# A change to a kernel

A Trainium2 kernel in Tile. Each change is traced through the code before it is run; then its result is given, and at the end why.

## The inputs

From the reference program:

~~~python
D_MODEL = 1024
BATCH = 1
SEQ = 512
DEPTH = 1
D_MIX = D_MODEL
CONV_W = D_MIX // 4
LRU_W = (D_MIX - CONV_W) // 2
GLA_V = D_MIX - CONV_W - LRU_W
CONV_K = 31
LRU_CONV_K = 4
LRU_BLOCKS = 6
LRU_BW = LRU_W // LRU_BLOCKS
LRU_C = 8.0
GLA_HEADS = 4
GLA_DV = GLA_V // GLA_HEADS
GLA_DK = GLA_DV // 2
GLA_RANK = 16
GLA_TAU = 16.0
GLA_CHUNK = 64
IN_WIDTH = 2 * CONV_W + 2 * LRU_W + 2 * GLA_HEADS * GLA_DK + GLA_V + GLA_RANK + GLA_V
N_GROUPS = 4
EXPERTS_PER_GROUP = 4
TOP_K = 2
D_EXPERT = D_MODEL // 2
EPS = 1e-6
DEPTH_2 = 2
GRID_W = 64
NA_HEADS = 8
NA_HEAD_DIM = 64
NA_WIN_ROWS = 8
NA_WIN_COLS = 16
NA_QCOL_BLOCK = NA_WIN_COLS
NA_KCOL_BLOCK = 2 * NA_WIN_COLS
SW_HEADS = 8
SW_KV_HEADS = 2
SW_HEAD_DIM = 64
SW_WINDOW = 128
SW_BLOCK = 128
REL_BUCKETS = 32
REL_MAX_DIST = 128
D_FF = 2816
N_BRANCHES = 2
NEG = -1e30
NA_WIDTH = NA_HEADS * NA_HEAD_DIM
SW_Q_WIDTH = SW_HEADS * SW_HEAD_DIM
SW_KV_WIDTH = SW_KV_HEADS * SW_HEAD_DIM
_drawn_inputs = setup_inputs
def setup_inputs(seed=0):
    out = dict(first_inputs(seed))
    for name, value in second_inputs(seed + 1).items():
        if name != "x":
            out[name + "_2"] = value
    return out
def setup_inputs(seed=0):
    import zlib
    import numpy as np
    out = dict(_drawn_inputs(seed))
    spreads = {}
    factors = {'g_mix': 6.214,
     'conv_dw_b': 7.455,
     'conv_ln_g': 8.0,
     'conv_ln_b': 8.0,
     'lru_conv_b': 6.082,
     'lru_b_a': 8.0,
     'lru_b_i': 8.0,
     'gla_b_gate': 8.0,
     'gla_norm_g': 8.0,
     'g_ffn': 5.124,
     'b_route_group': 8.0,
     'b_route_expert': 8.0,
     'mix_norm_2': 4.49,
     'b_gate_2': 8.0,
     'na_q_norm_2': 8.0,
     'na_k_norm_2': 8.0,
     'na_rpb_2': 5.418,
     'sw_q_norm_2': 8.0,
     'sw_k_norm_2': 8.0,
     'sw_sink_2': 8.0,
     't5_rel_table_2': 8.0}
    for name, (base, spread) in spreads.items():
        noise = np.random.default_rng([zlib.crc32(name.encode()), seed]).standard_normal(out[name].shape)
        drawn = base * np.exp(spread * noise) if base else spread * noise
        out[name] = __import__('jax').numpy.asarray(drawn.astype(out[name].dtype))
    for name, factor in factors.items():
        out[name] = (out[name] * factor).astype(out[name].dtype)
    return out
~~~

## The kernel

This version passes the check below. Parts that the changes do not touch are left out, as marked.

~~~python
import itertools
import math
from contextlib import ExitStack
import numpy as np
import concourse.bacc as bacc
import concourse.bass as bass
import concourse.tile as tile
from concourse import mybir
from concourse.bass_utils import run_bass_kernel_spmd
F32 = mybir.dt.float32
F32R = mybir.dt.float32r
I32 = mybir.dt.int32
AF = mybir.ActivationFunctionType
OP = mybir.AluOpType
AX = mybir.AxisListType
PSUM = bass.MemoryType.PSUM
DRAM = bass.MemoryType.DRAM
EPS = 1e-6
NEG = -1e30
P = 128
S = 512
D = 1024
KT = D // P
MT, MR, MB = 23, 4, 4
ORDER = "c0 q1 v l0 q0 r1 c1 r2 r2 r1 g r0 w l2 l1 r0 k w o"
NL = 3
FF = 22
FH = 11
def _ap(a, off, dims):
    return bass.AP(tensor=a.tensor, offset=a.offset + off, ap=[list(d) for d in dims])
class K:
    def __init__(self, ctx, tc, A):
        self.tc, self.nc, self.A = tc, tc.nc, A
        pool = lambda name, bufs, **kw: ctx.enter_context(tc.tile_pool(name=name, bufs=bufs, **kw))
# ... lines 35 to 42 left out
        self.ident = self.const([P, P], "ident")
        nc.gpsimd.memset(self.ident, 0.0)
        nc.gpsimd.affine_select(self.ident, self.ident, pattern=[[1, P]], compare_op=OP.not_equal,
                                fill=1.0, base=0, channel_multiplier=-1)
# ... lines 47 to 54 left out
    def nm(self, s):
        self.n += 1
        return f"{s}{self.n}"
    def const(self, shape, name, dt=F32):
        return self.cpool.tile(shape, dt, name=name, tag=name)
    def phase(self, ctx, name, tiles, raws=0):
        self.tpool = ctx.enter_context(self.tc.tile_pool(name=name, bufs=1, reuse_waits="tile"))
        self.tbufs, self.raws, self.nraw = tiles, raws, 0
        return self.tpool
    def t(self, dt=F32, name="t"):
        return self.tpool.tile([P, 512], dt, name=self.nm(name), tag="t", bufs=self.tbufs)
    def after(self, *ins):
        ctx = ExitStack()
        for i in ins:
            ctx.enter_context(self.tc.issue_after(i.ins))
        return ctx
    def xt(self, dt=F32):
        return self.xpool.tile([P, 512], dt, name=self.nm("x"), tag="x", bufs=13)
    def small(self, shape, name, dt=F32, bufs=4):
        return self.spool.tile(shape, dt, name=self.nm(name), tag=name, bufs=bufs)
    PS = {"mm": 2, "s": 2, "pt": 2, "o": 2}
    live = {}
    def free(self, tag, n=1):
        self.live[tag] -= n
    def ps(self, tag, held=False):
        if held:
            self.live[tag] = self.live.get(tag, 0) + 1
        return self.pspool.tile([P, 512], F32, name=self.nm(tag), tag=tag, bufs=self.PS[tag])
    def weights(self, src, width=2048):
        return self.convert(self.raw(src, width), width)
    def convert(self, raw, width=2048):
        nc = self.nc
        hi = self.wpool.tile([P, 2048], F32R, name=self.nm("hi"), tag="hi", bufs=3)
        lo = self.wpool.tile([P, 2048], F32R, name=self.nm("lo"), tag="lo", bufs=3)
        nc.scalar.copy(hi[:, :width], raw[:, :width])
        nc.vector.tensor_tensor(lo[:, :width], raw[:, :width], hi[:, :width].bitcast(F32), op=OP.subtract)
        return hi, lo
    def raw(self, src, width=2048):
        n = self.nraw % (3 + self.raws)
        self.nraw += 1
        pool, bufs = (self.wpool, 3) if n < 3 else (self.tpool, self.raws)
        raw = pool.tile([P, 2048], F32, name=self.nm("raw"), tag="raw", bufs=bufs)
        self.nc.sync.dma_start(raw[:, :width], src)
        return raw
    def mm3(self, out, lhs, rhs, first, last):
        mm = self.nc.tensor.matmul
        mm(out, lhsT=lhs[0], rhs=rhs[0], start=first, stop=False)
        mm(out, lhsT=lhs[0], rhs=rhs[1], start=False, stop=False)
        mm(out, lhsT=lhs[1], rhs=rhs[0], start=False, stop=last)
# ... lines 104 to 128 left out
class Interleave:
    def __init__(self, k):
        self.k, self.now, self.chains, self.fills = k, 0.0, [], []
    def chain(self, gen):
        self.chains.append([self.now, None, gen])
    def fill(self, gen):
        self.fills.append(gen)
    def _step(self, c):
        try:
            v = next(c[2])
        except StopIteration:
            self.chains.remove(c)
            return
        if isinstance(v[0], str):
            c[1] = v
        else:
            self.now += v[0]
            c[0], c[1] = self.now + v[1], None
# ... lines 147 to 166 left out
    def _idle(self, ok):
        later = [c[0] for c in self.chains if ok(c)]
        assert later, "chains wait for one another's banks"
        self.now = max(self.now + 0.1, min(later))
def block2(k, x, l, out=None, first=None):
    nc, A = k.nc, k.A
    def norm_operands(g, first=None):
        hi, lo, squares = [], [], []
        ssum = None
# ... lines 176 to 190 left out
    def spread(y):
        ps = k.ps("pt")
        for t in range(4):
            nc.tensor.matmul(ps[:, P * t:P * t + P], lhsT=y[:, t:t + 1].to_broadcast([P, P]), rhs=k.ident,
                             start=True, stop=True)
        r = k.t(name="r")
        nc.scalar.copy(r, ps)
        return r
    def first_scale(squares):
        ps = k.ps("pt")
# ... lines 201 to 215 left out
    def row_scale(ssum):
        ps = k.ps("pt")
        for t in range(4):
            nc.tensor.matmul(ps[:, t:t + 1], lhsT=ssum[:, P * t:P * t + P], rhs=k.ones_d, start=True, stop=True)
        y = k.inv_sqrt(ps[:, :4], 4, "rs")
        yield y
        yield spread(y)
    def ffn(pre, final, first=None):
        hi, lo, ssum = norm_operands(k.final_g2 if first else k.g2[pre][:, l], first)
        gu, dn = A[pre + "_gu"], A[pre + "_dn"]
# ... lines 226 to 228 left out
        def evacuate(pg, pu, hid):
            g, u = k.t(name="g"), k.t(name="u")
            nc.vector.tensor_tensor(g, pg, r, op=OP.mult)
            nc.scalar.activation(g, g, AF.Silu)
            nc.vector.tensor_tensor(u, pu, r, op=OP.mult)
            nc.gpsimd.tensor_tensor(u, u, g, op=OP.mult)
            h, o = k.t(F32R, "hh"), k.t(F32R, "hl")
            nc.scalar.copy(h, u)
            nc.vector.tensor_tensor(o, u, h.bitcast(F32), op=OP.subtract)
            hid.append((h, o))
# ... lines 239 to 275 left out
    per = lambda ap: ap.rearrange("p (g r c) -> p g r c", r=8, g=8)
    def head_norm(ps, tag, r, gain, natural, done):
        z = k.t(name="z")
        if natural:
# ... lines 280 to 287 left out
        ms = k.ps("pt", True)
# ... lines 289 to 294 left out
        ms = k.ps("pt", True)
# ... lines 296 to 301 left out
    def softmax_tail(p, lo, hi, nmx, sm, col):
        nc.scalar.activation(p[:, lo:hi], p[:, lo:hi], AF.Exp, bias=nmx[:, col:col + 1],
                             accum_out=sm[:, col:col + 1])
    def na_bias(h):
        raw = k.tpool.tile([P, 272], F32, name=k.nm("braw"), tag="braw", bufs=2)
        nc.gpsimd.dma_start(raw, k.na_src[l * 8 + h].rearrange("j r c n -> (j r c) n"))
        b = k.tpool.tile([P, 3, 4, 8, 8], F32, name=k.nm("bna"), tag="bna", bufs=2)
        for ty, off, order in ((0, 16, ((0, 4, 0),)), (1, 8, ((0, 1, 3), (1, 4, 0))), (2, 0, ((0, 4, 0),))):
            src = raw[:, off:off + 256].rearrange("p (r s c) -> p s r c", r=8, s=4)
            for s0, s1, g0 in order:
                m = k.na_mask[:, ty, s0:s1]
                nc.gpsimd.tensor_tensor(b[:, ty, s0:s1], src[:, g0:g0 + s1 - s0],
                                        m[:, :, None, :].to_broadcast([P, s1 - s0, 8, 8]), op=OP.add)
        return b.rearrange("p t s r c -> p t (s r c)")
    def transposed(grp, evac):
        pt = k.ps("pt", True)
        for a, src in enumerate(grp):
            nc.tensor.transpose(pt[:, P * a:P * a + P], src, k.ident)
        w = P * len(grp)
        pT = k.t(name="pT")
        (nc.scalar.copy if evac else nc.vector.tensor_copy)(pT[:, :w], pt[:, :w])
        k.free("pt")
        return pT
    def na_head(h, q, kk, vt, b, po, done):
        half = slice(64 * (h % 2), 64 * (h % 2) + 64)
        mx, sm = k.small([P, 4], "mx"), k.small([P, 4], "sm")
# ... lines 328 to 379 left out
    def split(ps, view=None):
        h, o = k.t(F32R, "oh"), k.t(F32R, "ol")
        if view is None:
            nc.scalar.copy(h, ps)
            nc.vector.tensor_tensor(o, ps, h.bitcast(F32), op=OP.subtract)
        else:
            src = nat(ps)
            nc.scalar.copy(per(h), src)
            nc.vector.tensor_tensor(per(o), src, per(h.bitcast(F32)), op=OP.subtract)
        return h, o
    def sw_head(hq, q, kk, vt, po, done):
        g = hq // 4
        half = slice(64 * g, 64 * g + 64)
        b = k.tpool.tile([P, 384], F32, name=k.nm("bsw"), tag="bsw", bufs=2)
# ... lines 394 to 432 left out
    def mix():
        hi, lo, ssum = norm_operands(k.g2["mix"][:, l])
        W = A["win2"]
# ... lines 436 to 439 left out
        def proj(blk, j):
            assert k.live.get("mm", 0) < k.PS["mm"]
            ps = k.ps("mm", True)
            for i in range(KT):
                c = slice((j * KT + i) * P, (j * KT + i + 1) * P)
                k.mm3(ps, (blk[0][:, c], blk[1][:, c]), (hi[i], lo[i]), i == 0, i == KT - 1)
                if i == 3:
                    yield 2.6
            st["ps"] = ps
            yield 2.6
        def heads(i, q, kk, vals, res, head, args, view):
            yield "o", 1
            po = k.ps("o", True)
            left = [2]
            def done():
                left[0] -= 1
                if not left[0]:
                    res[i] = split(po, view)
                    k.free("o")
            for a in args:
                yield from head(*a, po, done)
        def na_ready(i):
            if ("q", i) in st and ("k", i) in st:
                bias = [na_bias(h) for h in (2 * i, 2 * i + 1)]
                il.chain(heads(i, None, None, None, ona, na_head,
                               [(h, st["q", i], st["k", i], vt, b) for h, b in zip((2 * i, 2 * i + 1), bias)], None))
        def sw_ready(i):
            if ("sq", i) in st and "sk" in st and "sv" in st:
                il.chain(heads(i, None, None, None, osw, sw_head,
                               [(hq, st["sq", i], st["sk"], st["sv"]) for hq in (i, 4 + i)], "natural"))
        def put(key, ready):
            def done(z):
                st[key] = z
                ready()
            return done
        def sw_all():
            for i in range(4):
                if ("sq", i) in st and not st.get(("swd", i)) and "sk" in st and "sv" in st:
                    st["swd", i] = True
                    sw_ready(i)
        def values(vn):
            yield 0, 0.8
            yield "pt", 1
            pt = k.ps("pt", True)
            for n in range(4):
                nc.tensor.transpose(pt[:, P * n:P * n + P], vn[:, P * n:P * n + P], k.ident)
            vs = k.t(name="v")
            nc.scalar.copy(vs, pt)
            k.free("pt")
            st["sv"] = vs
            yield 0.5, 0.6
            sw_all()
# ... lines 492 to 562 left out
        def branch(blk, j, src):
            ps = k.ps("mm", True)
            for i in range(4):
                c = slice((4 * j + i) * P, (4 * j + i + 1) * P)
                k.mm3(ps, (blk[0][:, c], blk[1][:, c]), src[i], i == 0, i == 3)
            return ps
# ... lines 569 to 596 left out
def block2_consts(k, first):
# ... lines 598 to 628 left out
    ps = k.ps("pt")
# ... lines 630 to 632 left out
    line = k.dpool.tile([8, 512], F32, name="sw_vec", tag="sw_vec")
    nc.sync.dma_start(line, vec[:8])
    k.sw_src = k.dpool.tile([8, P, 384], F32, name="sw_src", tag="sw_src")
    nc.sync.dma_start(k.sw_src, _ap(line, 127, [[512, 8], [-1, P], [1, 384]]))
def na_windows(k):
    k.na_src = k.dpool.tile([16, 2, 8, 8, 272], F32, name="na_src", tag="na_src")
    for j in range(2):
        for c in range(8):
            k.nc.gpsimd.dma_start(k.na_src[:, j, :, c, :],
                                  _ap(k.A["na_rpb"], 255 - 8 * j - c, [[544, 16], [-32, 8], [1, 272]]))
class Block1:
    def __init__(self, k, ctx):
        self.k, self.nc, self.A = k, k.nc, k.A
        nc = self.nc
        self.vec = k.const([P, VEC_W], "vec")
        nc.scalar.dma_start(self.vec, self.A["vec"])
        self.v = {n: self.vec[:, a:a + w] for n, (a, w) in VEC.items()}
    def row(self, off, n):
        t = self.k.t(name="row")
        self.nc.gpsimd.dma_start(t[:, :n], _ap(self.A["rows"], off, [[0, P], [1, n]]))
        return t
    def mix(self):
        k, nc, A, v = self.k, self.nc, self.A, self.v
        with ExitStack() as ctx:
            self._mix(k.phase(ctx, "mix", 41))
            with self.k.tc.manual_schedule(engines={mybir.EngineType.PE}):
                self.out_project()
                self.route()
    def _mix(self, pool):
# ... lines 662 to 684 left out
        xT = []
# ... lines 686 to 693 left out
            pt = k.ps("pt")
# ... lines 695 to 700 left out
        for i in range(KT):
            if i < 3:
                raw = k.raw(A["ada0"][i])
            else:
                raw = k.wpool.tile([P, 2048], F32R, name=k.nm("ada"), tag=("hi", "lo")[i % 2], bufs=3).bitcast(F32)
# ... lines 706 to 720 left out
        hi, lo = [], []
# ... lines 722 to 732 left out
        def split2(z):
            h, o = k.t(F32R, "mh"), k.t(F32R, "ml")
            nc.scalar.mul(h, z, 0.5)
            nc.vector.scalar_tensor_tensor(o, z, 0.5, h.bitcast(F32), op0=OP.mult, op1=OP.subtract)
            return h, o
# ... lines 738 to 744 left out
        def taps(x, w, n, bias):
            u = k.t(name="u")
            nc.vector.tensor_scalar(u, x, w[:, n - 1:n], bias, op0=OP.mult, op1=OP.add)
            for d in range(n - 1, 0, -1):
                nc.vector.scalar_tensor_tensor(u[:, d:], x[:, :S - d], w[:, n - 1 - d:n - d], u[:, d:],
                                               op0=OP.mult, op1=OP.add)
            return u
        def conv_start(i, pv, pg):
            sg = k.t(name="sg")
            nc.scalar.activation(sg, pg, AF.Tanh, scale=0.5)
            nc.vector.scalar_tensor_tensor(sg, sg, 1.0, pv, op0=OP.add, op1=OP.mult)
            k.free("mm", 2)
            u = taps(sg, whalf[:, 31 * i:31 * i + 31], 31, v["conv_b"][:, i:i + 1])
            us.append(u)
            if len(us) == 2:
                il.chain(conv_norm())
# ... lines 761 to 763 left out
            pmn = k.ps("pt", True)
# ... lines 765 to 775 left out
            ps = k.ps("pt", True)
# ... lines 777 to 784 left out
            ps = k.ps("pt", True)
# ... lines 786 to 816 left out
        def lru_x(i, ps):
            x3 = k.t(name="x3")
            nc.scalar.copy(x3, ps)
            k.free("mm")
            xc = taps(x3, v["lru_cw"][:, 4 * i:4 * i + 4], 4, v["lru_cb"][:, i:i + 1])
            il.chain(lru(i, xc))
        def lru_y(i, ps):
            y, w, th = k.t(name="y"), k.t(name="w"), k.t(name="th")
            nc.scalar.activation(w, ps, AF.Square)
            nc.scalar.copy(y, ps)
            k.free("mm")
            nc.vector.tensor_scalar(w, w, 0.044715, 1.0, op0=OP.mult, op1=OP.add)
            nc.gpsimd.tensor_tensor(w, w, y, op=OP.mult)
            nc.scalar.activation(th, w, AF.Tanh, scale=math.sqrt(2.0 / math.pi))
            nc.vector.scalar_tensor_tensor(y, th, 1.0, y, op0=OP.add, op1=OP.mult)
            gy[i] = y
# ... lines 833 to 859 left out
        states = [pool.tile([P, 7, 192], F32, name=f"st{p}", tag=f"st{p}") for p in range(2)]
# ... lines 861 to 863 left out
        gmask = pool.tile([P, 512], F32, name="gmask", tag="gmask")
# ... lines 865 to 873 left out
        def gla_in(key, ps):
            t = k.t(name="qk")
            nc.scalar.copy(t, ps)
            k.free("mm")
            qk[key] = t
            if len(qk) == 4:
                il.chain(gla())
        def out_gate(t, ps):
            th, z = k.t(name="th"), k.t(name="z")
            nc.scalar.activation(th[:, :384], ps[:, :384], AF.Tanh, scale=0.5)
            nc.vector.scalar_tensor_tensor(z[:, :384], th[:, :384], 1.0, ps[:, :384], op0=OP.add, op1=OP.mult)
            k.free("mm")
            nc.gpsimd.tensor_tensor(z[:, :384], z[:, :384], norm_g[:, :384], op=OP.mult)
            sog[t] = z
        def gla():
# ... lines 889 to 892 left out
                ps = k.ps("pt", True)
# ... lines 894 to 945 left out
                pt = k.ps("pt", True)
# ... lines 947 to 1013 left out
            for i in range(3):
                yield "pt", 1
                pt = k.ps("pt", True)
                for t in range(4):
                    nc.tensor.transpose(pt[:, P * t:P * t + P], oo[t][:, P * i:P * i + P], k.ident)
                mixed[5 + i] = split2(pt)
                k.free("pt")
                yield 0.5, 0
        def mm_free():
            return k.live.get("mm", 0) < k.PS["mm"]
        def fm(blk, j):
            assert mm_free()
            ps = k.ps("mm", True)
            for i in range(KT):
                c = slice((j * KT + i) * P, (j * KT + i + 1) * P)
                k.mm3(ps, (blk[0][:, c], blk[1][:, c]), (hi[i], lo[i]), i == 0, i == KT - 1)
            return ps
        def tm(blks, t):
            assert mm_free()
            ps = k.ps("mm", True)
            for i in range(KT):
                wh, wl = blks[i // 4]
                c = slice((i % 4) * 384, (i % 4 + 1) * 384)
                tk = slice(P * t, P * t + P)
                k.mm3(ps[:, :384], (hi[i][:, tk], lo[i][:, tk]), (wh[:, c], wl[:, c]), i == 0, i == KT - 1)
            return ps
        W, WT = A["win_fm"], A["win_tm"]
        def conv(i):
            with k.after(*((last_a, last_v) if i else ())):
                blk = k.weights(W[i])
            pv = fm(blk, 0)
            yield 5.2
            pg = fm(blk, 1)
            conv_start(i, pv, pg)
            yield 5.2
        def qk_in(i):
            with k.after(last_a, last_v):
                blk = k.weights(W[2 + i])
            for j, n in enumerate("qk"):
                gla_in((n, i), fm(blk, j))
                yield 5.2
        def v_in():
            blks = [k.weights(WT[i], 1536) for i in range(2)]
            for t in range(4):
                ps = tm(blks, t)
                o = k.t(name="vt")
                nc.scalar.copy(o[:, :384], ps[:, :384])
                k.free("mm")
                vt.append(o)
                yield 3.9
        def lru_in(b):
            blk = k.weights(W[4 + b])
            for j in range(2):
                n = 2 * b + j
                (lru_y if n > 2 else lru_x)(n % 3, fm(blk, j))
                yield 5.2
        def gates():
            blks = [k.weights(WT[i], 1536) for i in range(2, 4)]
            for t in range(4):
                out_gate(t, tm(blks, t))
                yield 3.9
        with k.after(last_p):
            na_windows(k)
        def consts():
            block2_consts(k, self)
            yield 0
        self.rows, self.cact = {}, cact
        parts = {"c0": conv(0), "c1": conv(1), "q0": qk_in(0), "q1": qk_in(1), "v": v_in(), "l0": lru_in(0),
                 "l1": lru_in(1), "l2": lru_in(2), "g": gates(), "k": consts(), "w": self.router(), "o": self.out_first(mixed)}
        for i, n in enumerate(("gt1", "sh2", "g2")):
            parts[f"r{i}"] = self.ada_row(n)
        step = lambda g: (yield next(g))
        for n in ORDER.split():
            il.fill(parts[n] if ORDER.split().count(n) == 1 else step(parts[n]))
        il.run()
        self.mixed = mixed
    def ada_sum(self, ps, raw, kt, stop=True):
        self.nc.tensor.matmul(ps, lhsT=self.cact[:, kt:kt + 1].to_broadcast([P, P]), rhs=raw, start=kt == 0,
                              stop=stop and kt == KT - 1)
    def ada_row(self, name):
        k, nc, A = self.k, self.nc, self.A
        s = ("gt1", "sh2", "g2").index(name)
        self.rows[name] = []
        for h in range(2):
# ... lines 1098 to 1111 left out
    def gt2_row(self):
        k, nc, A = self.k, self.nc, self.A
        self.gt2 = [k.ps("s") for _ in range(2)]
        def load(n):
            raws = [k.t(name="ada") for _ in range(4)]
            for i, raw in enumerate(raws):
                nc.sync.dma_start(raw, A["ada1"][6 + n // 2, n % 2][:, 512 * i:512 * i + 512])
            return raws
# ... lines 1120 to 1124 left out
        for n in range(4):
            for i, raw in enumerate(raws.pop(0)):
                self.ada_sum(self.gt2[n // 2], raw, 4 * (n % 2) + i, False)
                if i == 3 and n < 2:
                    raws.append(load(n + 2))
                yield
            if n % 2:
                nc.tensor.matmul(self.gt2[n // 2], lhsT=k.ones[0:1, :], rhs=bias[n // 2][0:1], start=False, stop=True)
                yield
    def router(self):
        k, nc = self.k, self.nc
        line = k.dpool.tile([2, D], F32, name="row2", tag="row2")
        for j, n in enumerate(("g2", "sh2")):
            for h in range(2):
                nc.gpsimd.dma_start(line[j:j + 1, 512 * h:512 * h + 512], self.rows[n][h][0:1])
# ... lines 1140 to 1149 left out
        ps = k.ps("o", True)
# ... lines 1151 to 1154 left out
    def out_first(self, mixed):
        k = self.k
        self.out_blks = [k.weights(self.A["wout"][0, q]) for q in range(2)]
        self.out_ps = [k.ps("mm", True) for _ in range(2)]
        todo = list(range(KT))
        while todo:
            i = next((i for i in todo if mixed[i]), None)
            if i is None:
                yield None
                continue
            todo.remove(i)
            for t, ps in enumerate(self.out_ps):
                self.out_mm(ps, mixed[i], i, t, len(todo) == KT - 1, not todo)
            yield 1.3
        k.free("mm", 2)
    def out_mm(self, ps, z, i, t, first, last):
        tk, c = slice(P * t, P * t + P), slice((i % 4) * 512, (i % 4 + 1) * 512)
        self.k.mm3(ps, [a[:, tk] for a in z], [a[:, c] for a in self.out_blks[i // 4]], first, last)
    def out_project(self):
        k, nc, A, x, mixed, rows = self.k, self.nc, self.A, self.x, self.mixed, self.rows
        v = nc.vector
        ss = k.small([P, 8], "ss", bufs=2)
        self.hrows = k.dpool.tile([S, D], F32, name="moe_h", tag="moe_h")
# ... lines 1178 to 1181 left out
        def turned(t, h):
            pt = k.ps("pt")
            for i in range(4):
                nc.tensor.transpose(pt[:, P * i:P * i + P], x[t][h][:, P * i:P * i + P], k.ident)
            xT = k.t(name="hT")
            nc.scalar.copy(xT, pt)
            return xT
        def logits(t, h, xT):
            ps = pl[:, 80 * h + 20 * t:80 * h + 20 * t + 20]
            for i in range(4):
                nc.tensor.matmul(ps, lhsT=xT[:, P * i:P * i + P], rhs=self.wroute[:, 4 * h + i, :], start=i == 0,
                                 stop=i == 3)
            return ps
        def norm(t):
            s1 = k.small([P, 1], "s1")
            v.tensor_tensor(s1, ss[:, 2 * t:2 * t + 1], ss[:, 2 * t + 1:2 * t + 2], op=OP.add)
            return k.inv_sqrt(s1, 1, "r1", scale=1.0 / D)
        def store(t, h, z):
            nc.gpsimd.dma_start(self.hrows[P * t:P * t + P, 512 * h:512 * h + 512], z)
        todo, xT = [], []
        for n in range(9):
            h, t = divmod(n, 4)
            if n < 2:
                ps = self.out_ps[n]
            elif n < 8:
                if t == 0:
                    self.out_blks = [k.weights(A["wout"][h, q]) for q in range(2)]
                ps = k.ps("mm")
            for i in range(KT):
                if 1 < n < 8:
                    self.out_mm(ps, mixed[i], i, t, i == 0, i == KT - 1)
                elif n == 8 and i < 3:
                    next(self.spare)
                if n == 2 and i in (2, 4) or n > 2 and i == (2 if n < 8 else 1):
                    xT.append(turned(*todo[len(xT)]))
                if n == 2 and i in (5, 7) or n > 2 and i == (5 if n < 8 else 2):
                    prev = todo.pop(0)
                    pr = logits(*prev, xT.pop(0))
                    if prev[1]:
                        u = prev[0]
# ... lines 1222 to 1230 left out
            if n == 4:
                next(self.spare)
            if n == 5:
                self.ahead = [k.raw(A["moe"][0, b]) for b in range(3)]
# ... lines 1235 to 1242 left out
        for j in range(2):
            nc.scalar.activation(z[j], x[3][j], AF.Identity, scale=r)
        def last(j):
            for n, op in (("g2", OP.mult), ("sh2", OP.add)):
                (nc.gpsimd, v)[j].tensor_tensor(z[j], z[j], rows[n][j], op=op)
            store(3, j, z[j])
        self.last_rows = last
    def route(self):
        k, nc, A = self.k, self.nc, self.A
# ... lines 1252 to 1254 left out
        def spare(n):
            for _ in range(n):
                next(self.spare)
        sets = lg.rearrange("p t (g e) -> p (t g) e", e=4)
        one, other = (sets[:, :, None, :] if j else sets[:, :, :, None] for j in range(2))
        one, other = (a.to_broadcast([P, 20, 4, 4]) for a in (one, other))
        above, same = (k.t(name="set")[:, :320].rearrange("p (s a b) -> p s a b", a=4, b=4) for _ in range(2))
        place = k.small([P, 4, 5, 4], "place", bufs=1)
        v.tensor_tensor(same, other, one, op=OP.is_equal)
        v.tensor_tensor(above, other, one, op=OP.is_gt)
        v.tensor_tensor(same, same, self.earlier[:, None, :, :].to_broadcast([P, 20, 4, 4]), op=OP.mult)
        v.tensor_tensor(above, above, same, op=OP.add)
# ... lines 1267 to 1282 left out
        pr = k.ps("o")
        nc.tensor.matmul(pr[:, :80], lhsT=k.ones, rhs=prefix.rearrange("p t e -> p (t e)"), start=True, stop=False)
        nc.tensor.matmul(pr[:, :64], lhsT=self.before, rhs=an.rearrange("p t e -> p (t e)"), start=False, stop=True)
        self.last_rows(0)
        self.last_rows(1)
# ... lines 1288 to 1297 left out
        spare(1)
        self.index = self.tokens_of(self.rank)
        for _ in self.spare:
            pass
# ... lines 1302 to 1304 left out
        v.tensor_copy(self.most, mx)
        first = self.first[:, None, :].to_broadcast([P, 4, 16])
        v.tensor_tensor(tmp, eo, both(first), op=OP.mult)
        v.tensor_reduce(j8(self.ebase), tmp, axis=AX.X, op=OP.add)
        m = c8("m12")
# ... lines 1310 to 1331 left out
    def tokens_of(self, rank):
        k, nc = self.k, self.nc
        ps = k.ps("o")
        for j in range(2):
            sel = k.t(F32R, "sel")
            for t in range(4):
                c = slice(P * t, P * t + P)
                nc.vector.tensor_scalar(sel[:, c], self.slots, rank[:, 4 * j + t:4 * j + t + 1], None, op0=OP.is_equal)
                nc.tensor.matmul(ps[:, :16], lhsT=sel[:, c], rhs=self.teo[:, j, t, :],
                                 start=j == 0 and t == 0, stop=j == 1 and t == 3)
        idx = k.small([P, 16], "index", I32, bufs=4)
        nc.vector.tensor_copy(idx, ps[:, :16])
        return idx
    def gather(self, idx):
        k, nc = self.k, self.nc
        rows = k.tpool.tile([P, D], F32, name=k.nm("xg"), tag="rows", bufs=MB)
        nc.gpsimd.indirect_dma_start(out=rows, out_offset=None, in_=self.hrows,
                                     in_offset=bass.IndirectOffsetOnAxis(ap=idx, axis=0))
        return rows
    def turn(self, rows):
        k, nc = self.k, self.nc
        xe = []
        for g in range(2):
            pt = k.ps("pt")
            for i in range(4):
                nc.tensor.transpose(pt[:, P * i:P * i + P], rows[:, 512 * g + P * i:512 * g + P * i + P], k.ident)
            h, o = k.t(F32R, "xh"), k.t(F32R, "xl")
            nc.scalar.copy(h, pt)
            nc.vector.tensor_tensor(o, pt, h.bitcast(F32), op=OP.subtract)
            xe.append((h, o))
        return xe
    def gate_up(self, xe, weights):
        k, nc = self.k, self.nc
        pg, pu = k.ps("mm"), k.ps("s")
        for i in range(KT):
            c = slice(P * (i % 4), P * (i % 4) + P)
            x = [a[:, c] for a in xe[i // 4]]
            for ps in (pg, pu):
                k.mm3(ps, x, weights(), i == 0, i == KT - 1)
        g = k.t(name="g")
        nc.scalar.activation(g, pg, AF.Silu)
        nc.vector.tensor_tensor(g, pu, g, op=OP.mult)
        return g
    def down(self, g, weights):
        k, nc = self.k, self.nc
        pt = k.ps("pt")
        for f in range(4):
            nc.tensor.transpose(pt[:, P * f:P * f + P], g[:, P * f:P * f + P], k.ident)
        h, o = k.t(F32R, "hh"), k.t(F32R, "hl")
        nc.scalar.copy(h, pt)
        nc.vector.tensor_tensor(o, pt, h.bitcast(F32), op=OP.subtract)
        po = [k.ps("o") for _ in range(2)]
        for f in range(4):
            fs = slice(P * f, P * f + P)
            for q in range(2):
                k.mm3(po[q], (h[:, fs], o[:, fs]), weights(), f == 0, f == 3)
        return po
    def rows_of(self, po):
        y = self.k.tpool.tile([P, D], F32, name=self.k.nm("y"), tag="rows", bufs=MB)
        for q in range(2):
            self.nc.vector.tensor_tensor(y[:, 512 * q:512 * q + 512], po[q], self.rows["gt2"][q], op=OP.mult)
        return y
    def moe(self):
        with ExitStack() as ctx:
            self.k.phase(ctx, "moe", MT, MR)
            self._moe()
    def moe_consts(self):
        k, nc = self.k, self.nc
        self.before = k.const([P, P], "before")
        nc.gpsimd.affine_select(self.before, k.ones, pattern=[[1, P]], compare_op=OP.is_gt, fill=0.0, base=0,
                                channel_multiplier=-1)
        self.slots = k.const([P, P], "slots")
        nc.gpsimd.iota(self.slots, pattern=[[1, P]], base=0, channel_multiplier=0, allow_small_or_imprecise_dtypes=True)
        self.first = k.const([P, 16], "first")
        nc.gpsimd.iota(self.first, pattern=[[P, 16]], base=0, channel_multiplier=0, allow_small_or_imprecise_dtypes=True)
        self.tok = k.const([P, 4], "tok")
        nc.gpsimd.iota(self.tok, pattern=[[P, 4]], base=0, channel_multiplier=1, allow_small_or_imprecise_dtypes=True)
        self.earlier = k.const([P, 4, 4], "earlier")
        nc.gpsimd.affine_select(self.earlier, k.ones[:, :16].rearrange("p (a b) -> p a b", a=4), pattern=[[1, 4], [-1, 4]],
                                compare_op=OP.is_gt, fill=0.0, base=0, channel_multiplier=0)
        self.brow = k.const([P, 20], "brow")
        nc.gpsimd.dma_start(self.brow, _ap(self.A["rows"], ROW_ROUTE, [[0, P], [1, 20]]))
    def _moe(self):
        k, nc, W = self.k, self.nc, self.A["moe"]
        self.rows["gt2"] = []
        for h in range(2):
            o = k.t(name="gt2")
            nc.scalar.copy(o, self.gt2[h])
            self.rows["gt2"].append(o)
        order = []
        for e in range(17):
            order += [(e, b) for b in range(4) if e < 16] + [(e - 1, b) for b in (4, 5) if e]
        raws, ready = self.ahead, []
        k.nraw = len(raws)
        todo = iter(order[len(raws):])
        def load(n):
            raws.extend(k.raw(W[b]) for b in itertools.islice(todo, n))
        def convert():
            ready.append(k.convert(raws.pop(0)))
            load(1)
        def stream():
            for _ in order:
                if not ready:
                    convert()
                w = ready.pop(0)
                for j in range(4):
                    yield [a[:, 512 * j:512 * j + 512] for a in w]
        weights = stream().__next__
        self.y = k.dpool.tile([16 - NL, P, D], F32, name="moe_y", tag="moe_y")
        load(MR)
        for _ in range(2):
            convert()
        self.more()
        rows = {e: self.gather(self.index[:, e:e + 1]) for e in range(2)}
        xe, g = {0: self.turn(rows.pop(0))}, {}
        self.late, self.xT = [], []
        add = self.combine(self.rank, NL)
        for e in range(17):
            if e < 14:
                rows[e + 2] = self.gather(self.index[:, e + 2:e + 3])
            if e < 16:
                g[e] = self.gate_up(xe.pop(e), weights)
            if e < NL:
                self.late_slots(e)
            if e < 15:
                xe[e + 1] = self.turn(rows.pop(e + 1))
            if e > 16 - NL:
                next(add, None)
            if e:
                po = self.down(g.pop(e - 1), weights)
                if e <= 16 - NL:
                    nc.gpsimd.dma_start(self.y[e - 1], self.rows_of(po))
                else:
                    self.late_rows(e - 17 + NL, po)
                if e > 16 - NL:
                    next(add, None)
            if e == 15:
                for i in range(KT):
                    self.residual(i)
                    for n in range(NL - 1):
                        self.late_sum(n, i)
    def late_slots(self, n):
        k, nc = self.k, self.nc
        e = 16 - NL + n
        def wide(cols):
            ps = k.ps("pt")
            for t in range(4):
                nc.tensor.matmul(ps[:, P * t:P * t + P], lhsT=cols[:, t, e:e + 1].to_broadcast([P, P]), rhs=k.ident,
                                 start=True, stop=True)
            return ps
        rank = wide(self.late_rank)
        one = k.t(name="one")
        nc.vector.tensor_scalar(one, rank, 1.0, self.tok[:, 0:1], op0=OP.subtract, op1=OP.is_equal)
        o = k.xt(F32R) if n == NL - 1 else k.t(F32R, "slots")
        nc.scalar.copy(self.grouped(o), self.natural(one))
        w = k.small([P, 1], "slotw", bufs=NL)
        nc.vector.tensor_tensor_reduce(one, wide(self.late_w), one, 1.0, 0.0, OP.mult, OP.add, w)
        self.late.append([o, w])
    natural = staticmethod(lambda a: a.rearrange("p (r g c) -> p r g c", g=8, r=8))
    grouped = staticmethod(lambda a: a.rearrange("p (g r c) -> p r g c", g=8, r=8))
    def late_rows(self, n, po):
        k, nc = self.k, self.nc
        tile = k.xt if n == NL - 1 else k.t
        for q in range(2):
            y, h, o = k.t(name="y"), tile(F32R), tile(F32R)
            nc.vector.scalar_tensor_tensor(y, po[q], self.late[n][1], self.rows["gt2"][q], op0=OP.mult, op1=OP.mult)
            nc.scalar.copy(h, y)
            nc.vector.tensor_tensor(o, y, h.bitcast(F32), op=OP.subtract)
            self.late[n].append((h, o))
    def late_sum(self, n, i):
        ps = self.k.ps("pt")
        c = slice(P * (i % 4), P * (i % 4) + P)
        for j, a in enumerate(self.late[n][2 + i // 4]):
            self.nc.tensor.matmul(ps, lhsT=a[:, c], rhs=self.late[n][0], start=j == 0, stop=j == 1)
        self.nc.vector.tensor_tensor(self.xT[i], self.xT[i], ps, op=OP.add)
    def residual(self, i):
        k, nc = self.k, self.nc
        pt = k.ps("pt")
        for t in range(4):
            nc.tensor.transpose(pt[:, P * t:P * t + P], self.x[t][i // 4][:, P * (i % 4):P * (i % 4) + P], k.ident)
        o = k.xt()
        (nc.scalar.copy if i % 2 else nc.vector.tensor_copy)(self.grouped(o), self.natural(pt))
        self.xT.append(o)
    def arrive(self, i):
        self.late_sum(NL - 1, i)
    def combine(self, rank, late=0):
        k, nc = self.k, self.nc
        v = nc.vector
        c8 = lambda n, dt=F32: k.small([P, 8], n, dt, bufs=2)
        slot, w, i, sloti = c8("slot"), c8("wk"), c8("in"), c8("sloti", I32)
        v.tensor_scalar(slot, rank, 0.0, float(P - 1), op0=OP.max, op1=OP.min)
        v.tensor_tensor(i, slot, rank, op=OP.is_equal)
        if late:
            v.scalar_tensor_tensor(i, self.ebase, float(P * (16 - late)), i, op0=OP.is_lt, op1=OP.mult)
        v.tensor_tensor(w, self.w, i, op=OP.mult)
        v.tensor_tensor(slot, slot, self.ebase, op=OP.add)
        v.tensor_tensor(slot, slot, i, op=OP.mult)
        v.tensor_copy(sloti, slot)
        y = self.y.rearrange("e p d -> (e p) d")
        def fetch(t):
            both = []
            for j in range(2):
                b = k.tpool.tile([P, D], F32, name=k.nm("yg"), tag="rows", bufs=MB)
                nc.gpsimd.indirect_dma_start(out=b, out_offset=None, in_=y, in_offset=bass.IndirectOffsetOnAxis(
                    ap=sloti[:, 4 * j + t:4 * j + t + 1], axis=0))
                both.append(b)
            return both
        def add(t, both):
            for h in range(2):
                xt = self.x[t][h]
                c = slice(512 * h, 512 * h + 512)
                for j in range(2):
                    v.scalar_tensor_tensor(xt, both[j][:, c], w[:, 4 * j + t:4 * j + t + 1], xt, op0=OP.mult, op1=OP.add)
        ahead = 2 if late else 1
        got = [fetch(t) for t in range(ahead)]
        yield
        for t in range(4):
            add(t, got.pop(0))
            if t + ahead < 4:
                got.append(fetch(t + ahead))
            if t == 1:
                yield
    def more(self):
        k, nc, A, tc = self.k, self.nc, self.A, self.k.tc
        tab = k.dpool.tile([P, 16], I32, name="index", tag="index")
        more_y = k.dpool.tile([16, P, D], F32, name="more_y", tag="more_y")
        most = nc.values_load(self.most[0:1, 0:1], min_val=0, max_val=S)
        W = A["moe"]
        def weights(e):
            for b in range(6):
                for j in range(4):
                    raw, hi, lo = k.t(name="mraw"), k.t(F32R, "mhi"), k.t(F32R, "mlo")
                    nc.sync.dma_start(raw, W[bass.ds(e, 1), b].rearrange("o p n -> (o p) n")[:, 512 * j:512 * j + 512])
                    nc.scalar.copy(hi, raw)
                    nc.vector.tensor_tensor(lo, raw, hi.bitcast(F32), op=OP.subtract)
                    yield hi, lo
        with tc.If(most > P):
            first, self.y = self.y, more_y
            for b in range(1, 4):
                rank = k.small([P, 8], "rankb", bufs=1)
                nc.vector.tensor_scalar(rank, self.rank, float(-P * b), None, op0=OP.add)
                nc.gpsimd.dma_start(tab, self.tokens_of(rank))
                with tc.For_i(0, 16, 1) as e:
                    idx = k.small([P, 1], "idx1", I32, bufs=1)
                    nc.gpsimd.dma_start(idx, tab[:, bass.ds(e, 1)])
                    w = weights(e)
                    nxt = lambda: next(w)
                    y = self.rows_of(self.down(self.gate_up(self.turn(self.gather(idx)), nxt), nxt))
                    nc.gpsimd.dma_start(more_y[bass.ds(e, 1)].rearrange("o p n -> (o p) n"), y)
                for _ in self.combine(rank):
                    pass
            self.y = first
def _tiles(w, cols):
    kk = w.shape[0] // P
    return w.reshape(kk, P, -1)[:, :, cols].transpose(1, 0, 2)
def _feat(v):
    v = np.asarray(v)
    v = v.reshape(*v.shape[:-1], -1, P)
    return np.ascontiguousarray(np.moveaxis(v, -1, 0))
def _buckets():
    rel = np.arange(-255, 256)
    nb, exact = 16, 8
    n = np.abs(rel)
    large = exact + (np.log(np.maximum(n, 1) / exact) / np.log(128 / exact) * (nb - exact)).astype(np.int32)
    large = np.minimum(large, nb - 1)
    return ((rel > 0) * nb + np.where(n < exact, n, large)).astype(np.int32)
VEC, VEC_W = {}, 0
# ... lines 1599 to 1602 left out
ROW_G_FFN, ROW_NORM_G, ROW_ROUTE, ROW_N = 4096, 5120, 5504, 5524
# ... lines 1604 to 1613 left out
    slot = lambda c0, h, g: np.concatenate([c0 + 48 * h + ar(48), g])
# ... lines 1615 to 1652 left out
def pack2(a):
    o = {}
    L = 2
    for pre in ("ffn1", "ffn2"):
        g, u, d = (a[f"{pre}_w_{n}_2"] for n in ("gate", "up", "down"))
        gu = np.stack([g, u], 0).reshape(2, L, KT, P, FF, P).transpose(1, 4, 3, 2, 0, 5)
        o[pre + "_gu"] = np.ascontiguousarray(gu).reshape(L, FF, P, 2048)
# ... lines 1660 to 1695 left out
    mask = np.zeros((P, 3, 4, 8), np.float32)
    for ty, (cb, ks, order) in enumerate(((0, 0, (0, 1, 2, 3)), (1, 8, (3, 0, 1, 2)), (3, 32, (0, 1, 2, 3)))):
        col = 16 * cb + qc
        st = np.clip(col - 8, 0, 48)
        for s, g in enumerate(order):
            kc = ks + 8 * g + ar(8)
            ok = (kc[None] >= st[:, None]) & (kc[None] < st[:, None] + 16)
# ... lines 1703 to 1712 left out
def build(tc, A, out):
    with ExitStack() as ctx:
        k = K(ctx, tc, A)
        b = Block1(k, ctx)
        b.mix()
        b.moe()
        k.phase(ctx, "block2", 41)
        x = b.xT
        block2(k, x, 0, first=b)
        block2(k, x, 1, out)
def kernel(**inputs):
    a = {n: np.asarray(v) for n, v in inputs.items()}
    args = {**pack1(a), **pack2(a)}
    nc = bacc.Bacc("TRN2", target_bir_lowering=False, num_devices=1)
    A = {n: nc.dram_tensor(f"in_{n}_dram", v.shape, mybir.dt.from_np(v.dtype), kind="ExternalInput").ap()
         for n, v in args.items()}
    out = nc.dram_tensor("out_0_dram", (KT, P, S), F32, kind="ExternalOutput").ap()
    with tile.TileContext(nc) as tc:
        build(tc, A, out)
    r = run_bass_kernel_spmd(nc, [{f"in_{n}_dram": v for n, v in args.items()}], core_ids=[0])
    o = r.results[0]["out_0_dram"].reshape(D, 8, 8, 8).transpose(2, 1, 3, 0)
    return np.ascontiguousarray(o).reshape(1, S, D)
~~~

## The check

Each version is built for the chip and then run in the instruction-level simulator with its race detector on. The run must end, and the outputs must be finite and agree with the reference within bounds. A version can fail by a data race, a semaphore race, a deadlock, NaN or inf, wrong values, a read of memory that it has not written, or a refusal by the build. The simulator fills memory that was never written with NaN and refuses most reads of bytes that still belong to an earlier tile. Tile gives a tile its slot at its first write; tiles of one tag take their slots in the order in which the code first writes them, while other ready work may be reordered; a deadlock over slots is found when the kernel is built.

## Change 1, to the kernel above

~~~diff
--- before.py
+++ after.py
@@ -1446,30 +1446,29 @@
         xe, g = {0: self.turn(rows.pop(0))}, {}
         self.late, self.xT = [], []
         add = self.combine(self.rank, NL)
-        for e in range(17):
-            if e < 14:
-                rows[e + 2] = self.gather(self.index[:, e + 2:e + 3])
-            if e < 16:
-                g[e] = self.gate_up(xe.pop(e), weights)
-            if e < NL:
-                self.late_slots(e)
-            if e < 15:
-                xe[e + 1] = self.turn(rows.pop(e + 1))
-            if e > 16 - NL:
-                next(add, None)
-            if e:
-                po = self.down(g.pop(e - 1), weights)
-                if e <= 16 - NL:
-                    nc.gpsimd.dma_start(self.y[e - 1], self.rows_of(po))
-                else:
-                    self.late_rows(e - 17 + NL, po)
+        with k.tc.manual_schedule(engines={mybir.EngineType.PE}):
+            for e in range(17):
+                if e < 14:
+                    rows[e + 2] = self.gather(self.index[:, e + 2:e + 3])
+                if e < 16:
+                    g[e] = self.gate_up(xe.pop(e), weights)
+                if e < NL:
+                    self.late_slots(e)
+                if e < 15:
+                    xe[e + 1] = self.turn(rows.pop(e + 1))
                 if e > 16 - NL:
                     next(add, None)
-            if e == 15:
-                for i in range(KT):
-                    self.residual(i)
-                    for n in range(NL - 1):
-                        self.late_sum(n, i)
+                if e == 16:
+                    for i in range(4):
+                        self.residual(i)
+                if e:
+                    po = self.down(g.pop(e - 1), weights)
+                    if e <= 16 - NL:
+                        nc.gpsimd.dma_start(self.y[e - 1], self.rows_of(po))
+                    else:
+                        self.late_rows(e - 17 + NL, po)
+            for i in range(4, KT):
+                self.residual(i)
     def late_slots(self, n):
         k, nc = self.k, self.nc
         e = 16 - NL + n
@@ -1482,8 +1481,11 @@
         rank = wide(self.late_rank)
         one = k.t(name="one")
         nc.vector.tensor_scalar(one, rank, 1.0, self.tok[:, 0:1], op0=OP.subtract, op1=OP.is_equal)
-        o = k.xt(F32R) if n == NL - 1 else k.t(F32R, "slots")
-        nc.scalar.copy(self.grouped(o), self.natural(one))
+        o = k.xt(F32R) if n else k.t(F32R, "slots")
+        if n:
+            nc.scalar.copy(self.grouped(o), self.natural(one))
+        else:
+            nc.scalar.copy(o, one)
         w = k.small([P, 1], "slotw", bufs=NL)
         nc.vector.tensor_tensor_reduce(one, wide(self.late_w), one, 1.0, 0.0, OP.mult, OP.add, w)
         self.late.append([o, w])
@@ -1491,29 +1493,32 @@
     grouped = staticmethod(lambda a: a.rearrange("p (g r c) -> p r g c", g=8, r=8))
     def late_rows(self, n, po):
         k, nc = self.k, self.nc
-        tile = k.xt if n == NL - 1 else k.t
+        tile = k.xt if n else k.t
         for q in range(2):
             y, h, o = k.t(name="y"), tile(F32R), tile(F32R)
             nc.vector.scalar_tensor_tensor(y, po[q], self.late[n][1], self.rows["gt2"][q], op0=OP.mult, op1=OP.mult)
             nc.scalar.copy(h, y)
             nc.vector.tensor_tensor(o, y, h.bitcast(F32), op=OP.subtract)
             self.late[n].append((h, o))
-    def late_sum(self, n, i):
-        ps = self.k.ps("pt")
+    def late_sum(self, ps, i, first, last, start):
         c = slice(P * (i % 4), P * (i % 4) + P)
-        for j, a in enumerate(self.late[n][2 + i // 4]):
-            self.nc.tensor.matmul(ps, lhsT=a[:, c], rhs=self.late[n][0], start=j == 0, stop=j == 1)
-        self.nc.vector.tensor_tensor(self.xT[i], self.xT[i], ps, op=OP.add)
+        for n in range(first, last + 1):
+            for j, a in enumerate(self.late[n][2 + i // 4]):
+                self.nc.tensor.matmul(ps, lhsT=a[:, c], rhs=self.late[n][0], start=start and n == first and j == 0,
+                                      stop=n == last and j == 1, skip_group_check=not start)
     def residual(self, i):
         k, nc = self.k, self.nc
         pt = k.ps("pt")
         for t in range(4):
             nc.tensor.transpose(pt[:, P * t:P * t + P], self.x[t][i // 4][:, P * (i % 4):P * (i % 4) + P], k.ident)
+        self.late_sum(pt, i, 0, 0, False)
         o = k.xt()
         (nc.scalar.copy if i % 2 else nc.vector.tensor_copy)(self.grouped(o), self.natural(pt))
         self.xT.append(o)
     def arrive(self, i):
-        self.late_sum(NL - 1, i)
+        ps = self.k.ps("pt")
+        self.late_sum(ps, i, 1, NL - 1, True)
+        self.nc.vector.tensor_tensor(self.xT[i], self.xT[i], ps, op=OP.add)
     def combine(self, rank, late=0):
         k, nc = self.k, self.nc
         v = nc.vector
~~~

### Trace

1. The diff, hunk by hunk.
- Hunk 1, `_moe`: the expert loop goes under `manual_schedule(engines={PE})`; the second `next(add, None)` is removed; `residual(0..3)` moves to e == 16 before `down`, `residual(4..7)` after the loop; the `late_sum` calls at e == 15 go. Touches `self.x`, `add`, tags "x", "pt", "rows".
- Hunk 2, `late_slots`: `o` comes from tag "x" for n = 1, 2 (before: n = 2 only); n = 0 is copied without regrouping.
- Hunk 3, `late_rows`: `h`, `o` come from tag "x" for n = 1, 2.
- Hunk 3, `late_sum`/`residual`: expert n = 0 is accumulated with `start=False` onto the transposes in `pt`.
- Hunk 3, `arrive`: sums n = 1, 2 in a fresh "pt" tile and adds it to `xT[i]`.

2. Does `combine` still finish its four adds? With NL = 3, `e > 13` holds for e = 14, 15, 16. The generator has two yields: the first `next` runs to the yield after `got`, the second runs t = 0, 1, the third runs t = 2, 3 and ends. Before: calls at e = 14 (two) and e = 15 (first) finished it. After: e = 14, 15, 16, three calls. The third precedes `residual(0)` in the code at e = 16, so the transposes read `self.x` after all adds. All four tokens tiles are covered.

3. Are the rows of `self.y` written before `fetch`? `self.y[e - 1]` is written for e = 1..13, rows 0..12 of 13. The first `fetch` is at e = 14, as before. Tag "rows" (4 bufs): `fetch(0)`, `fetch(1)` take four tiles at e = 14. The last gathered tile `rows[15]` is read by `turn` at e = 14, just before, so it releases. At e = 15 `add(0)` frees two for `fetch(2)`, `add(1)` two for `fetch(3)`. No `rows_of` runs after e = 13. This tag closes.

4. Does `late[0]` hold its rows when `residual` reads it? `late_rows(e - 14, po)` gives n = 0 at e = 14, n = 1 at e = 15, n = 2 at e = 16. `residual(0..3)` at e = 16 reads `late[0][2]`, and `residual(4..7)` reads `late[0][3]`, both written at e = 14. `arrive` reads n = 1, 2 after the loop. Every name is written first.

5. Is the accumulation onto transposes right? Four fp32 transposes write columns 0..127, 128..255, 256..383, 384..511 of one 2 KiB bank, then two matmuls with `start=False` write all 512. The Trainium skill, "PSUM — Partial Sum Buffer", states that a `first_mm` write clears the written-bits of the whole bank, that a matmul without it overwrites where the bit is clear, and that an fp32 transpose sets the bits of its own columns. If each transpose carries `first_mm`, only columns 384..511 accumulate and tokens 0..383 lose the residual: finite, wrong values. If none does, the passing code's transposes would add to stale data, so some clearing exists. The flags `nc.tensor.transpose` emits are not printed; this stays a possible fault at run time. Layout agrees: `pt` is in natural token order and the n = 0 slot tile is now natural; n = 1, 2 are grouped like `xT`.

6. Tag "x": `xt` has `bufs=13`. Count for the passing code first. `late_slots(2)`: 1. `residual` at e = 15: 8. `late_rows(2)`: `tile(F32R), tile(F32R)` for q = 0, 1: 4. Total 13, exactly the constant, all live at the end of `_moe` because `arrive` is not called there. This match suggests `self.x` is not held in this tag, or else is released in time; its allocation is left out.

7. The same count after the change, in write order:
- e = 1: slot tile n = 1 (1). e = 2: slot tile n = 2 (2).
- e = 15: `late_rows(1)`: h, o for q = 0 (3, 4), for q = 1 (5, 6).
- e = 16: `xT[0..3]` (7..10); `late_rows(2)`: q = 0 (11, 12), q = 1 h (13), o (14).
- after the loop: `xT[4..7]` (15..18).
Eighteen tiles against 13 slots. Tile 14 needs a release before its first write.

8. Which tile can release? Slot tiles 1 and 2 are `rhs` of every `arrive(i)`, i = 0..7. Tiles 5, 6, 13, 14 are read by `arrive(4..7)`. `xT` tiles live into `block2`. Tiles 3, 4, 11, 12 are read by `arrive(0..3)` only, which needs tiles 1, 2, 3, 4, 7..12, all within the first 13. If `arrive(0..3)` could run early, four slots free: tiles 14..17. Tile 18, `xT[7]`, needs a fifth. The candidates: tiles 1, 2, 5, 6, 13, 14 are read by the matmuls of `arrive(7)`; `xT[0..6]` are the residual stream.

9. Can `arrive` overtake? It calls `self.k.ps("pt")`, tag "pt", 2 bufs, and tiles of one tag are first written in code order. `arrive` is called nowhere in the printed `_moe`; `build` runs `b.moe()` and then `block2(k, x, 0, first=b)`, so its "pt" tiles come after those of `residual(4..7)`. The calling lines in `norm_operands` are left out. The chain: `residual(4)` and `residual(5)` take both "pt" slots. `pt` of `residual(4)` releases only after the copy into `o = k.xt()`, tile 15. Tile 15 waits for an "x" slot, behind tile 14. Every release in step 8 needs `arrive` matmuls, which need a "pt" tile written after those of `residual(6)` and `residual(7)`, which need the slot `residual(4)` holds. The early run supposed in step 8 is therefore impossible. `xT[0..3]` cannot release either: `arrive(0..3)` still has to update them. The waits form a cycle.

10. Remaining places. Tag "t" (MT = 23) holds fewer long-lived tiles than before: n = 1 moved out, n = 0 stays from e = 14 to the end; two `gt2`, one slot tile and four rows, no growth. The "t" pool closes with the phase after `residual(7)`, its last reader. The `manual_schedule` block fixes PE order to code order; `turn`, `gate_up` and `down` consume tiles produced earlier in the code, so no further cycle is seen, and it only hardens the one in step 9. Operands: `nc.scalar.copy(o, one)` writes F32R from F32 in SBUF as other copies do; `arrive` adds with one PSUM input on VectorE, which is legal. No pool grows, so no space sum is needed.

11. Weighing. The slot cycle of steps 7 to 9 holds on every schedule: 18 tiles of tag "x" must be live with `bufs=13` unchanged by the diff, and it is found when the kernel is built, before any instruction is simulated. The accumulation of step 5 is only possible and would come later. The passing count of exactly 13 supports the reading. The forecast is a deadlock over slots reported by the build.

Verdict before the run: it deadlocks (chance of passing: 4 in 100).

### Result

The version deadlocked.

~~~text
DeadlockException: Deadlock detected!
Tile pt1316_5907 (needed by I-5908, InstMatmult from kernel.py::1513) is waiting for a slot of tag 'pt' of pool 'ps' (bufs=2); all of that tag's slots are held by pt1312_5889, pt1314_5898.
Tile hi1381_6175 (needed by I-6177, InstTensorCopy from kernel.py::89) is waiting for a slot of tag 'hi' of pool 'w' (bufs=3); all of that tag's slots are held by hi1325_5936, hi1327_5952, hi1376_6119.
Tile x1311_5877 (needed by I-5880, InstTensorTensor from kernel.py::1501) is waiting for a slot of tag 'x' of pool 'x' (bufs=13); all of that tag's slots are held by x1307_5870, x1308_5871, x1310_5876, x1_90, x2_92, x3_94, x4_96, x5_98, x6_100, x7_102, x801_3656, x840_3822, x8_104.
Tile raw1426_6468 (needed by I-6469, InstDMACopy from kernel.py::97) is waiting for a slot of tag 'raw' of pool 'w' (bufs=3); all of that tag's slots are held by raw1380_6173, raw1406_6332, raw1416_6400.
If the tiles on a line above must be live at the same time, raise bufs= for their tag or give some of them another tag.
  line 1735, in kernel: with tile.TileContext(nc) as tc:
~~~

## Trying a fix

The x line of the message decides. x1311 is `o` for q = 1 in `late_rows(1)` at e = 15. The 13 holders are x1 to x8 (`self.x`, likely, its allocation being left out), slot tiles x801 and x840, and x1307, x1308, x1310: 8 + 2 + 3. `self.x` is released only by `residual` at e = 16, whose copies need later x tiles; so pt1312 and pt1314 stay held. The change set this off by moving n = 1 to tag "x". Even past it, 8 + 2 + 8 tiles must outlive the phase. A repair must reduce those: n = 1 is ready before `residual`, so it can be accumulated there beside n = 0 and stay in tag "t". The last four residuals must also precede `late_rows(2)`, or its four tiles fill the tag before `self.x` drains.

~~~diff
--- before.py
+++ after.py
@@ -1467,7 +1467,8 @@
                         nc.gpsimd.dma_start(self.y[e - 1], self.rows_of(po))
                     else:
+                        if e == 16:
+                            for i in range(4, KT):
+                                self.residual(i)
                         self.late_rows(e - 17 + NL, po)
-            for i in range(4, KT):
-                self.residual(i)
     def late_slots(self, n):
         k, nc = self.k, self.nc
@@ -1482,6 +1483,6 @@
         one = k.t(name="one")
         nc.vector.tensor_scalar(one, rank, 1.0, self.tok[:, 0:1], op0=OP.subtract, op1=OP.is_equal)
-        o = k.xt(F32R) if n else k.t(F32R, "slots")
-        if n:
+        o = k.xt(F32R) if n == NL - 1 else k.t(F32R, "slots")
+        if n == NL - 1:
             nc.scalar.copy(self.grouped(o), self.natural(one))
         else:
@@ -1494,5 +1495,5 @@
     def late_rows(self, n, po):
         k, nc = self.k, self.nc
-        tile = k.xt if n else k.t
+        tile = k.xt if n == NL - 1 else k.t
         for q in range(2):
             y, h, o = k.t(name="y"), tile(F32R), tile(F32R)
@@ -1512,5 +1513,5 @@
         for t in range(4):
             nc.tensor.transpose(pt[:, P * t:P * t + P], self.x[t][i // 4][:, P * (i % 4):P * (i % 4) + P], k.ident)
-        self.late_sum(pt, i, 0, 0, False)
+        self.late_sum(pt, i, 0, NL - 2, False)
         o = k.xt()
         (nc.scalar.copy if i % 2 else nc.vector.tensor_copy)(self.grouped(o), self.natural(pt))
@@ -1518,5 +1519,5 @@
     def arrive(self, i):
         ps = self.k.ps("pt")
-        self.late_sum(ps, i, 1, NL - 1, True)
+        self.late_sum(ps, i, NL - 1, NL - 1, True)
         self.nc.vector.tensor_tensor(self.xT[i], self.xT[i], ps, op=OP.add)
     def combine(self, rank, late=0):
~~~

Tag "x" holds 9 tiles, reaches 13 after `residual(3)`, drops to 9, returns to 13 after `residual(7)`, drops to 9, and ends at 13 with `late_rows(2)`. Tag "t" peaks near 20 of 23, and no pool grows. The remaining risk is step 5: if every transpose clears the bank's written-bits, the matmuls overwrite columns 0 to 383 and the values are wrong. That flag is not printed, so the outcome is close to even. Chance of passing: 56 in 100.

The patched version gave wrong values.

~~~text
output 0 (1, 512, 1024): relative error 1.260e+00 (under 2e-2 is asked for); farthest at (0, 382, 160): -18.001569747924805 for 21.59064483642578
~~~

### A second try, on top of the first

The run shows that the slot deadlock is gone and that the fault which it hid now shows: relative error 1.260e+00, farthest at token 382, feature 160. Token 382 lies in columns 256 to 383 of `pt`. Step 5 named the order: four transposes write one bank, each likely with a start flag that clears the whole bank's written-bits, so only columns 384 to 511 stay set. `late_sum` with start=False then overwrites columns 0 to 383, and the residual of those tokens is lost. A repair that still accumulates in this bank needs only one start per bank, on a write that covers all 512 columns. Expert n = 0 can open the group, identity matmuls can add `self.x` without a start, and n = 1 can close it over all columns. `skip_group_check` then has no use and goes.

~~~diff
--- before.py
+++ after.py
@@ -1502,16 +1502,18 @@
             nc.vector.tensor_tensor(o, y, h.bitcast(F32), op=OP.subtract)
             self.late[n].append((h, o))
-    def late_sum(self, ps, i, first, last, start):
+    def late_sum(self, ps, i, first, last, start, stop=True):
         c = slice(P * (i % 4), P * (i % 4) + P)
         for n in range(first, last + 1):
             for j, a in enumerate(self.late[n][2 + i // 4]):
                 self.nc.tensor.matmul(ps, lhsT=a[:, c], rhs=self.late[n][0], start=start and n == first and j == 0,
-                                      stop=n == last and j == 1, skip_group_check=not start)
+                                      stop=stop and n == last and j == 1)
     def residual(self, i):
         k, nc = self.k, self.nc
         pt = k.ps("pt")
+        self.late_sum(pt, i, 0, 0, True, False)
         for t in range(4):
-            nc.tensor.transpose(pt[:, P * t:P * t + P], self.x[t][i // 4][:, P * (i % 4):P * (i % 4) + P], k.ident)
-        self.late_sum(pt, i, 0, NL - 2, False)
+            nc.tensor.matmul(pt[:, P * t:P * t + P], lhsT=self.x[t][i // 4][:, P * (i % 4):P * (i % 4) + P],
+                             rhs=k.ident, start=False, stop=False)
+        self.late_sum(pt, i, 1, NL - 2, False)
         o = k.xt()
         (nc.scalar.copy if i % 2 else nc.vector.tensor_copy)(self.grouped(o), self.natural(pt))
~~~

The first late matmul sets the bits of all 512 columns, and every later write of the group adds: the n = 0 second half, four identity matmuls whose product is the transpose of `self.x`, and both halves of n = 1. Tile counts and release order stay as in the version that ran to its end. The new risks are a refusal of narrow F32 matmuls inside an F32R group, though `route` has a narrower write in an open group, and another source of wrong values. Chance of passing: 86 in 100.

The patched version passed the check.

The run shows that the slots suffice and that the single start gives the right values; it does not show the peak of tag "t", and the version was not run on a chip. It cures both faults. Expert n = 1 leaves `arrive`, no `residual` follows the loop, and matmuls replace transposes. "released only by `residual` at e = 16" is false: `residual(4..7)` ran after the loop. "on a write that covers all 512 columns" asks too much: by the PSUM page, a start at t = 0 alone suffices. "A repair must reduce those" is too strict as well: the message also names a larger `bufs`, though the printed lines do not show whether there is room for it. The transposes' flag was a guess.

## Why change 1 failed

Two rules decide the case. By the check's text and the message, a tile needs a free slot at its first write, in code order within its tag. The passing code met `residual` with 8 + 1 = 9 x tiles, which left four slots for `xT[0..3]`. By the Trainium skill's PSUM page, each start clears the whole bank's bits in the quadrants that it writes; in the passing code `late_sum` used its own "pt" tile, so nothing was accumulated onto transposes.

On a chip. The build stops while the instructions are being ordered, so no program exists and nothing reaches a chip.

The trace in hindsight. Right tag, wrong tile. Step 6, "`self.x` is not held in this tag", guessed at left-out lines: eight early tiles hold slots, and its other branch, "released in time", fits only the old code. Step 7, "Eighteen tiles" and "Tile 14 needs a release": there are 8 + 18 = 26, and the stall comes at its tile 6, the 14th. Step 8, "all within the first 13", is false: its tiles 7..12 are the 15th to the 20th. Step 9, "`residual(4)` and `residual(5)` take both": by their numbers, which follow x1311, pt1312 and pt1314 belong to `residual(0)` and `residual(1)`, and the release waits on `residual`, not on `arrive`. Step 11, "The passing count of exactly 13 supports the reading": the passing code writes 8 + 13 = 21 tiles up to the end of `_moe`. The reported cycle is earlier than the one of steps 7 to 9. Step 5's doubt was real: once the slots closed, the first try gave finite, wrong values, and the patched version with one start per bank passed. Its place after the deadlock was judged rightly.

To carry over. When a change moves tiles into a tag with fixed `bufs`, count the live tiles at each first write, including those allocated in an earlier phase. Check that the reader which releases a slot does not itself queue behind the waiting tile through another tag. When a matmul is to accumulate onto earlier writes of a bank, look for starts in the same bank and quadrants: the first of those writes may carry one, but any start after it clears the bits of what was written before, and the matmul then overwrites instead of adding.
